# A change to a kernel

A Trainium2 kernel in raw Bass for eight cores. Each change is traced through the code before it is run; then its result is given, and at the end why.

## The inputs

From the reference program:

~~~python
D_MODEL = 2048
BATCH = 16
SEQ = 256
DEPTH = 1
DEC_BATCH = 2
DEC_SEQ = 1024
GRID_W = 64
N_DIR = 2
A_W = D_MODEL // 2
B_W = D_MODEL - A_W
DK_A = 128
DV_A = 128
H_A = A_W // DV_A
DV_B = 256
DK_B = DV_B // 2
H_B = B_W // DV_B
CONV_W = 3
CHUNK = 64
FFN = 4 * D_MODEL
EPS = 1e-6
SPLIT_SIZES = (3 * A_W, A_W, N_DIR * H_A, N_DIR * H_A,
               H_B * DK_B, H_B * DK_B, B_W, B_W, N_DIR * H_B, N_DIR * H_B)
PROJ_W = sum(SPLIT_SIZES)
def setup_inputs(seed: int = 0) -> dict:
    key = jax.random.key(seed)
    ks = jax.random.split(key, 32)
    nrm = jax.random.normal
    d = D_MODEL
    dt = jnp.exp(jax.random.uniform(ks[17], (DEPTH, N_DIR, H_A), minval=np.log(1e-3), maxval=np.log(1e-1)))
    return {
        'x_prompt': nrm(ks[0], (BATCH, SEQ, d), jnp.float32),
        'x_sample': nrm(ks[1], (DEC_BATCH, DEC_SEQ, d), jnp.float32),
        'state_delta': 0.05 * nrm(ks[2], (DEC_BATCH, DEPTH, N_DIR, H_A, DK_A, DV_A), jnp.float32),
        'state_mlstm_C': 0.1 * nrm(ks[3], (DEC_BATCH, DEPTH, N_DIR, H_B, DK_B, DV_B), jnp.float32),
        'state_mlstm_n': 0.1 * nrm(ks[4], (DEC_BATCH, DEPTH, N_DIR, H_B, DK_B), jnp.float32),
        'state_mlstm_m': 0.5 * nrm(ks[5], (DEC_BATCH, DEPTH, N_DIR, H_B), jnp.float32),
        'c': nrm(ks[6], (DEC_BATCH, d), jnp.float32),
        'c_ctx': nrm(ks[7], (d,), jnp.float32),
        'w_ada': 0.5 * d ** -0.5 * nrm(ks[8], (DEPTH, d, 6 * d), jnp.float32),
        'b_ada': 0.01 * nrm(ks[9], (DEPTH, 6 * d), jnp.float32),
        'norm_mix_pre': 1.0 + 0.05 * nrm(ks[10], (DEPTH, d), jnp.float32),
        'norm_mix_post': 1.0 + 0.05 * nrm(ks[11], (DEPTH, d), jnp.float32),
        'norm_ffn_pre': 1.0 + 0.05 * nrm(ks[12], (DEPTH, d), jnp.float32),
        'norm_ffn_post': 1.0 + 0.05 * nrm(ks[13], (DEPTH, d), jnp.float32),
        'w_in': d ** -0.5 * nrm(ks[14], (DEPTH, d, PROJ_W), jnp.float32),
        'conv_w': CONV_W ** -0.5 * nrm(ks[15], (DEPTH, 3 * A_W, CONV_W), jnp.float32),
        'a_log': jnp.log(jax.random.uniform(ks[16], (DEPTH, N_DIR, H_A), minval=1.0, maxval=16.0)),
        'dt_bias': dt + jnp.log(-jnp.expm1(-dt)),
        'norm_a': 1.0 + 0.05 * nrm(ks[18], (DEPTH, DV_A), jnp.float32),
        'mlstm_ibias': -1.0 + 0.1 * nrm(ks[19], (DEPTH, N_DIR, H_B), jnp.float32),
        'mlstm_fbias': jax.random.uniform(ks[20], (DEPTH, N_DIR, H_B), minval=3.0, maxval=6.0),
        'norm_b': 1.0 + 0.05 * nrm(ks[21], (DEPTH, DV_B), jnp.float32),
        'w_out': d ** -0.5 * nrm(ks[22], (DEPTH, d, d), jnp.float32),
        'w_ffn1': d ** -0.5 * nrm(ks[23], (DEPTH, d, FFN), jnp.float32),
        'w_ffn2': FFN ** -0.5 * nrm(ks[24], (DEPTH, FFN, d), jnp.float32),
    }
~~~

## The kernel

This version passes the check below. Parts that the changes do not touch are left out, as marked.

~~~python
import numpy as np
import concourse.bass as bass
import concourse.mybir as mybir
from concourse.bass_utils import run_bass_kernel_spmd
F32 = mybir.dt.float32
BF16 = mybir.dt.bfloat16
F32R = mybir.dt.float32r
AF = mybir.ActivationFunctionType
ALU = mybir.AluOpType
AX = mybir.AxisListType
D = 2048
KC = 16
NT = 1280
NE = 512
NO = NT - NE
NTILE = NT // 128
HOFF, HLEN = [0, 512], [512, 256]
FFN = 8192
EPS = 1e-6
BIG = 30000.0
NCORES = 8
NR = 5
QSC = float(128 ** -0.5)
NA = 64
NU = 96
CNAMES = ['ident', 'trif', 'trib', 'onesl', 'onesr', 'maskf', 'maskb', 'm01f', 'm01b']
P_COND, P_BADA, P_NRM, P_CW, P_NAB, P_FLG, P_GP, P_SM, P_MR, NPRM = 0, 32, 128, 192, 264, 267, 269, 317, 325, 328
LANE = [[0, 1, 2, 3, 4, 5, 6, 7], [8, 9, 7, 6, 5, 4, 9, 8]]
# ... lines 29 to 50 left out
def parts(kind):
    return [(512, 1024), (1024, 1280)] if kind in ('q', 'g', 'bq', 'bo0', 'bo1') else [(0, 512), (512, 1024), (1024, 1280)]
def in_row(kinds, h):
    g, at = [], 0
    for kind in kinds:
        for p, (c0, c1) in enumerate(parts(kind)):
            g.append((at // 8, at % 8, 'f%d' % (len(g) % 2), (kind, h, p)))
            at += (c1 - c0) // 128
    return g
# ... lines 60 to 81 left out
def count_fill():
    n = {'f0': 0, 'f1': 0, 'f2': 0}
    pos, bank = {}, {}
    for it in range(-1, 13):
        for s, u, b, g in fill_of(it):
            pos[g] = n[b]
            bank[g] = b
            n[b] += 1
    return pos, bank
FPOS, FBANK = count_fill()
ADA1 = 32
COL = {'q': (0, 1), 'k': (8, 1), 'v': (16, 1), 'g': (24, 1), 'bq': (32, 1), 'bk': (36, 1),
       'bv0': (40, 2), 'bv1': (41, 2), 'bo0': (48, 2), 'bo1': (49, 2)}
def steps_of(g):
    c0, c1 = parts(g[0])[g[2]]
    return (c1 - c0) // 128
def ends():
    e = {}
    for it in range(-1, 11):
        for s, u, b, g in fill_of(it):
            if g[0] in COL:
                at = 8 * (8 * it + s) + u + steps_of(g)
                e.setdefault((at // 8, at % 8), []).append(g)
    return e
ENDED = ends()
def last_uses():
    w = [('out', c, 0, (0,)) for c in range(16)] + [('out', c, 0, (1,)) for c in range(16)]
    w += [('w1', c, 0, (0,)) for c in range(8)]
    for c in range(8, 32):
        w.append(('w1', c, 0, (0, 1)))
        if c % 3 == 1:
            w.append(('w1', c // 3 - 3, 0, (1,)))
    w += [('w2', c, q, (0, 1)) for c in range(16) for q in (1, 0)]
    w += [('w1', c, 0, (0, 1)) for c in range(32, 64)]
    w += [('w2', c, q, (0, 1)) for c in range(14) for q in (2, 3)]
    return w + [('w2', c, q, (p,)) for p in (0, 1) for c in (14, 15) for q in (2, 3)]
LUSE = last_uses()
# ... lines 119 to 137 left out
WL = weight_order()
WI = {k: i for i, (k, at) in enumerate(WL)}
# ... lines 140 to 157 left out
WDONE = used_up()
def build():
    nc = bass.Bass("TRN2", target_bir_lowering=False)
    cat, offs = make_consts()
    NCF = cat.shape[1]
    def din(name, shape):
        return nc.dram_tensor(name, list(shape), F32, kind="ExternalInput").ap()
    def dout(name, shape):
        return nc.dram_tensor(name, list(shape), F32, kind="ExternalOutput").ap()
# ... lines 167 to 177 left out
    st_m = dout("st_m", [8, 5])
    scr_t = nc.dram_tensor("scr_fm", [32, NT], F32)
    scr = scr_t.ap()
    SEMS = {}
    def sem(name):
        if name not in SEMS:
            SEMS[name] = nc.alloc_semaphore(name=name)
        return SEMS[name]
    def sb(name, shape, dtype):
        return nc.alloc_sbuf_tensor(name, list(shape), dtype)
    scopes = []
    def sbs(name, shape, dtype):
        g = nc.sbuf_tensor(name, list(shape), dtype)
        h = g.__enter__()
        scopes[-1].append(g)
        return h
    def close_scope():
        for g in reversed(scopes.pop()):
            g.__exit__(None, None, None)
    PR = sb("prmt", [128, NPRM], F32)
    ONESB = sb("onesb", [128, 128], BF16)
    IDB = sb("identb", [128, 128], BF16)
    EPSC = sb("epsc", [128, 2], F32)
    WB = [sb("wb%d" % i, [128, 16, 128], BF16) for i in range(NR)]
# ... lines 202 to 209 left out
    CF = sbs("cf", [128, NCF], F32)
    hT = sbs("hT", [128, KC, NT], BF16)
    NFL = sbs("nfl", [128, 1], F32)
    CWF = sbs("cwf", [128, 2, 24], F32)
    EM0 = sbs("em0", [128, 8], F32)
    EMF = sbs("emf", [128, 40], F32)
    negA = sbs("negA", [128, 16], F32)
    EG = sbs("eg", [128, NTILE, 2, 24], F32)
    DS = sbs("ds", [128, NTILE, 104], F32)
    OSS = sbs("oss", [128, 6], F32)
    JNK = sbs("jnk", [128, 2, 256], BF16)
    scopes.append([])
    X = sbs("x", [128, KC, NT], F32)
    SQX = [sbs("sqx%d" % i, [128, NT], BF16) for i in range(2)]
    RVX = sbs("rvx", [128, NT], F32)
    close_scope()
    scopes.append([])
    GR = [sbs("graw%d" % i, [128, NO], BF16) for i in range(3)]
    OO = [sbs("oo%d" % i, [128, 6, 128], F32) for i in range(2)]
    OS = sbs("osum", [128, 6, 128], F32)
    STG = [sbs("stg%d" % i, [128, 2, 128], F32) for i in range(2)]
    CIN = [sbs("cin%d" % i, [128, 2, 257], F32) for i in range(2)]
    scopes.append([])
    RAW = [sbs("raw%d" % i, [128, NT], F32) for i in range(2)]
    Y3 = [sbs("ycv%d" % i, [128, NT], F32) for i in range(3)]
    VSB = sbs("vsb", [128, NT], BF16)
    QN = [sbs("qn0", [128, NO], BF16), None]
    KN = [sbs("kn0", [128, NT], BF16), None]
    scopes.append([])
    TZ = sbs("tz", [128, NTILE, 40], F32)
    TG = sbs("tg", [128, NTILE, 40], F32)
    GL = sbs("gl", [128, NTILE, 24], F32)
    LI = sbs("li", [128, NTILE, 8], F32)
    LBT = sbs("lbt", [128, NTILE, 2, 8], F32)
    CS = sbs("cs", [128, NTILE, 24], F32)
    TOT = sbs("tot", [128, NTILE, 2, 24], F32)
    TRX = sbs("trx", [128, NTILE, 72], F32)
    FM = sbs("fm", [32, NT], F32)
    LFT = sbs("lft", [8, NT], F32)
    LIT = sbs("lit", [8, NT], F32)
    CUM = sbs("cum", [8, NT], F32)
    VMX = sbs("vmx", [8, NT], F32)
    ONE8 = sbs("one8", [8, 256], F32)
    MX4 = sbs("mx4", [8, 5], F32)
    MF = sbs("mf", [8, 5], F32)
    EMS = sbs("ems", [8, 5], F32)
    XD = sbs("xd", [8, 8, 5], F32)
    sbs("behind_x", [128, 1280], F32)
    GW = sbs("gw", [128, KC, 48], BF16)
    close_scope()
    SA = [sbs("sa%d" % d, [128, 128], F32) for d in range(2)]
    SAb = [sbs("sab%d" % d, [128, 128], BF16) for d in range(2)]
    UU = [sbs("uu%d" % i, [128, 2, 128], F32) for i in range(2)]
    WT = [sbs("wt%d" % i, [128, 2, 128], BF16) for i in range(2)]
    ATT = [sbs("att%d" % i, [128, 2, 128], BF16) for i in range(3)]
    QG = [sbs("qg%d" % i, [128, 2, 128], BF16) for i in range(3)]
    KD = [sbs("kd%d" % i, [128, 2, 128], BF16) for i in range(3)]
    VN = [sbs("vn%d" % d, [128, 128], BF16) for d in range(2)]
    BC = [sbs("bc%d" % i, [128, 2, 2, 128], F32) for i in range(2)]
    GE = [sbs("ge%d" % i, [128, 2, 4, 128], F32) for i in range(2)]
    KQ = sbs("kkqk", [128, 2, 2, 128], F32)
    MLR = [sbs("mlr%d" % i, [128, 3, 2, 128], F32) for i in range(2)]
    CQP = [sbs("cqp%d" % i, [128, 2, 2, 128], F32) for i in range(2)]
    CHR = [sbs("chr%d" % i, [128, 2, 128], F32) for i in range(2)]
    TTB = sbs("ttb", [128, 2, 128], BF16)
    KBG = [sbs("kbg%d" % i, [128, 2, 128], BF16) for i in range(2)]
    VB = [sbs("vbt%d" % i, [128, 2, 128], BF16) for i in range(2)]
    SD = [sbs("sd%d" % i, [128, 2, 128], F32) for i in range(2)]
    QN[1] = sbs("qn1", [128, NO], BF16)
    KN[1] = sbs("kn1", [128, NT], BF16)
    KT = [sbs("kt%d" % i, [128, NTILE, 128], BF16) for i in range(2)]
    VT = [sbs("vt%d" % i, [128, NTILE, 128], BF16) for i in range(2)]
    close_scope()
    scopes.append([])
    QB = [None, None]
    KBB = [None, None]
    OG = [None, None]
    KTB = [None, None]
    VE = [None, None]
    KBF = sbs("kbf", [128, NT], F32)
    VBR = sbs("vbr", [128, 2, NT], BF16)
    for i in range(2):
        if i == 1:
            HB = [sbs("hb%d" % j, [128, 6, 256], F32) for j in range(2)]
# ... lines 294 to 298 left out
    HS = sbs("hs", [128, 6, 256], F32)
    DW = [sbs("dw%d" % i, [128, 2, 128], BF16) for i in range(2)]
    KP = [sbs("kp%d" % i, [128, 2, 128], BF16) for i in range(2)]
    TM = [sbs("tm%d" % d, [128, 2], F32) for d in range(2)]
    CN = [sbs("cn%d" % d, [128, 257], F32) for d in range(2)]
    CNb = [sbs("cnb%d" % d, [128, 264], BF16) for d in range(2)]
    STGB = [sbs("stgb%d" % i, [128, 2, 257], F32) for i in range(2)]
# ... lines 306 to 310 left out
    FT = sbs("ft", [128, KC, NO], F32)
    RTB = sbs("rtb", [128, 32, NO], BF16)
    RV = [sbs("rv%d" % p, [128, HLEN[p]], F32) for p in range(2)]
    SQT = [sbs("sqt%d" % i, [128, 512], BF16) for i in range(2)]
    RL = [sbs("rl%d" % i, [128, 512], F32) for i in range(2)]
    RLH = [sbs("rlh%d" % i, [128, 512], F32) for i in range(2)]
    close_scope()
    H2 = yT
    PS = {n: nc.alloc_psum_tensor("ps_" + n, [128, 512], F32)
          for n in ('f0', 'f1', 'f2', 'k', 'i', 'j', 's0', 's1')}
    PSD = [PS['s0'], PS['s1']]
    PDC = [PS['i'], PS['j']]
    def cf(name):
        o, n = offs[name]
        return CF[:, o:o + n]
    def par(c0, n=1):
        return PR[:, c0:c0 + n]
    def wb(i):
        return WB[i % NR]
    def rvt(h):
        return RAW[3 * h % 2]
    def sqb(h):
        return RAW[(3 * h + 1) % 2][:].bitcast(BF16)
    def par2(c0, n):
        return PR[:, c0:c0 + n].unsqueeze(2).to_broadcast([128, n, 2])
    def pcol(c0, c1, k):
        return PR[:, c0:c1].unsqueeze(1).to_broadcast([128, k, c1 - c0])
    def tiles(m):
        return (LANE[0][m % 8], LANE[1][m % 8])
    def dirs(m):
        return (0, 0 if m % 8 < 2 else 1)
    def lanes_out(m):
        return (1,) if m % 8 < 4 else (0, 1)
    def outs(d, c):
        return c if d == 1 else 8 * (c // 16) + max(0, c % 16 - 8)
    def own(t, k=1):
        return slice((t - 4) * 128, (t - 4 + k) * 128)
    def opart(p):
        return slice(HOFF[p], HOFF[p] + HLEN[p])
    def evacuated(e, g):
        e.wait_ge(sem(FBANK[g] + '_fr'), FPOS[g] + 1)
    MO = [offs['maskf'][0], offs['maskb'][0]]
    MASKS = CF[:, MO[0]:MO[0] + 768].rearrange("p (d m n) -> p d m n", d=2, m=3)
    GPS = PS['s0'][:, 0:480].rearrange("p (t n) -> p t n", t=NTILE)
    GTR = ['i', 'j', 'f2']
    ADAB = ['k', 's0', 's1', 'f2']
    def sp_first(e):
        e.dma_start(PR[:], prm).then_inc(sem('prm'), 16)
        for q in range(4):
            e.dma_start(X[:, 4 * q:4 * q + 4, :], xT[512 * q:512 * q + 512, :].rearrange("(k p) n -> p k n", p=128)
                        ).then_inc(sem('x%d' % q), 16)
        e.dma_start(CF[:], cst).then_inc(sem('cst'), 16)
    def pool_first(e):
        e.memset(ONESB[:], 1.0)
        e.memset(EPSC[:, 0:1], EPS)
        e.memset(EPSC[:, 1:2], 1.0).then_inc(sem('cons'), 1)
        for i in range(ADA1 + NR):
            if i >= NR:
                e.wait_ge(sem(WDONE[i - NR][0]), WDONE[i - NR][1])
            (kind, c), at = WL[i]
            e.dma_start(wb(i)[:].rearrange("p k n -> p (k n)"), wsrc[kind][c]).then_inc(sem('w%d' % (i % NR)), 16)
            if i == 24:
                e.dma_start(GW[:].rearrange("p k n -> p (k n)"), w_gate).then_inc(sem('gw'), 16)
# ... lines 374 to 421 left out
    def dve_first(e):
# ... lines 423 to 432 left out
        e.wait_ge(sem('cst'), 16)
        e.tensor_copy(IDB[:], cf('ident')).then_inc(sem('idb'), 1)
        e.wait_ge(sem('nega'), 1)
        e.tensor_scalar(negA[:], negA[:], -1.0, None, ALU.mult).then_inc(sem('nega2'), 1)
# ... lines 437 to 453 left out
    def sp_gates(e):
        e.wait_ge(sem('fm'), 3)
        e.dma_start(scr, FM[:]).then_inc(sem('scr'), 16)
        e.wait_ge(sem('mf'), 1)
        e.dma_start(st_m, MF[:]).then_inc(sem('st_m'), 16)
    def pe_gates(e, n, u):
        if (n, u) == (-8, 5):
# ... lines 461 to 479 left out
    def act_gates(e, n, u):
# ... lines 481 to 484 left out
        if (n, u) == (-7, 2):
            e.wait_ge(sem('g_tr'), 1)
            e.activation(FM[:, 0:512], PS['i'][0:32, :], AF.Copy).then_inc(sem('fm'), 1)
            e.activation(FM[:, 512:1024], PS['j'][0:32, :], AF.Copy).then_inc(sem('fm'), 1)
            e.activation(FM[:, 1024:1280], PS['f2'][0:32, 0:256], AF.Copy).then_inc(sem('fm'), 1)
            e.wait_ge(sem('ds'), 1)
            e.activation(EG[:].rearrange("p t c n -> p (t c n)"), TOT[:].rearrange("p t c n -> p (t c n)"), AF.Exp)
# ... lines 492 to 494 left out
            e.activation(DS[:, :, 64:88], DS[:, :, 64:88], AF.Exp)
            e.activation(DS[:, :, 96:104], DS[:, :, 96:104], AF.Exp).then_inc(sem('dse'), 1)
        if (n, u) == (-6, 2):
            e.wait_ge(sem('mf'), 1)
            e.activation(EMS[:], MF[:], AF.Exp, scale=-1.0).then_inc(sem('ems'), 1)
    def dve_gates(e, n, u):
        if (n, u) == (-8, 0):
# ... lines 502 to 509 left out
            e.scalar_tensor_tensor(TZ[:, :, 32:40], GPS[:, :, 40:48], -1.0, pcol(P_GP + 40, P_GP + 48, NTILE),
                                   ALU.mult, ALU.subtract).then_inc(sem('tz'), 1)
        if (n, u) == (-8, 3):
            e.wait_ge(sem('tg'), 3)
# ... lines 514 to 519 left out
        if (n, u) == (-8, 6):
# ... lines 521 to 541 left out
            e.tensor_tensor(DS[:, :, 16:32], CS[:, :, 0:16], LBT[:].rearrange("p t d n -> p t (d n)"), ALU.add)
            e.tensor_tensor(DS[:, :, 80:88], LI[:], CS[:, :, 16:24], ALU.subtract).then_inc(sem('ds0'), 1)
            e.wait_ge(sem('ds0'), 1)
            e.wait_ge(sem('cs'), 2)
# ... lines 546 to 577 left out
            e.wait_ge(sem('ems'), 1)
# ... lines 579 to 581 left out
        if (n, u) == (-5, 4):
            e.wait_ge(sem('g_em'), 1)
            e.tensor_copy(EMF[:], PS['k'][:, 0:40]).then_inc(sem('emf'), 1)
    SLOTS = range(-8, 102)
    WAT = {}
    for i in range(ADA1 + NR, len(WL)):
        WAT.setdefault(WL[i - NR][1], []).append(i)
    SILU = {(3, 4): ('k', 0), (3, 5): ('q', 0), (3, 6): ('g', 0), (3, 7): ('v', 0), (4, 0): ('g', 1)}
    CWI = [1, 0, 2]
    CONV = {(1, 3): (0, 0), (1, 4): (0, 1), (1, 5): (0, 2), (2, 1): (1, 0), (2, 2): (1, 1), (2, 3): (1, 2),
            (3, 3): (2, 0), (3, 4): (2, 1), (3, 5): (2, 2)}
    FILL = {}
# ... lines 594 to 596 left out
    def sp_mix(e):
        sp_gates(e)
        e.wait_ge(sem('scr'), 16)
        e.wait_ge(sem('dse'), 1)
        for n in SLOTS:
            m = n + 1
            if 0 <= m < NA:
                h = m // 8
                if m >= 2:
                    e.wait_ge(sem('ga'), m - 1)
                    e.wait_ge(sem('geb'), m - 1)
                for d in range(2):
                    src = bass.AP(scr_t, (16 * dirs(m)[d] + 8 + h) * NT + tiles(m)[d] * 128, [[0, 128], [-8 * NT, 2], [1, 128]])
                    e.dma_start(BC[m % 2][:, d], src).then_inc(sem('bc%d' % (m % 2)), 16)
            if -4 <= n < 60 and n % 8 == 4:
                h = n // 8 + 1
                if h >= 2:
                    for d in range(2):
                        e.wait_ge(sem('sd%d' % d), 16 * (h - 2) + 2 + 4 * d)
                e.dma_start(SD[h % 2][:], sdelta[:, h].rearrange("d p n -> p d n")).then_inc(sem('sdl%d' % (h % 2)), 16)
            if 60 <= n < 92 and n % 8 == 4:
                b = n // 8 - 7
                if b >= 2:
# ... lines 620 to 635 left out
    def pool_mix(e):
        for n in SLOTS:
            it, s = n // 8, n % 8
            h = it + 1
            for u in range(8):
# ... lines 641 to 647 left out
                    e.wait_ge(sem('slu'), 3 * h + 2)
                    e.tensor_tensor(sqb(h)[:, 0:NO], Y3[1][:, NE:NT], Y3[1][:, NE:NT], ALU.mult).then_inc(sem('sq'), 1)
                if 0 <= n < NA and u == 3:
                    p = n % 2
                    if n >= 2:
                        e.wait_ge(sem('j_ev'), 6 * (n - 2) + 1)
                    e.wait_ge(sem('kq_sb'), n + 1)
                    e.wait_ge(sem('gea'), n + 1)
                    e.tensor_tensor(MLR[p][:, 0].bitcast(F32R), KQ[:, 0], GE[p][:, :, 0, :], ALU.mult).then_inc(sem('m'), 1)
                    e.tensor_tensor(MLR[p][:, 1].bitcast(F32R), KQ[:, 0], GE[p][:, :, 1, :], ALU.mult)
                    idb = cf('ident').unsqueeze(1).to_broadcast([128, 2, 128])
                    e.tensor_tensor(MLR[p][:, 2].bitcast(F32R), idb, MLR[p][:, 0], ALU.subtract
                                    )._wait_ge(sem('m'), n + 1).then_inc(sem('mlr'), 1)
                if 0 <= n < NA and u == 5:
                    hh, ts = n // 8, tiles(n)
                    if n >= 3:
                        e.wait_ge(sem('kv0'), 2 * (n - 2))
                        e.wait_ge(sem('kv1'), 2 * (n - 2))
                    e.wait_ge(sem('geb'), n + 1)
                    e.wait_ge(sem('qn'), hh + 1)
                    for d in lanes_out(n):
                        ins = e.tensor_tensor(QG[n % 3][:, d, :], QN[hh % 2][:, own(ts[d])], GE[n % 2][:, d, 3, :], ALU.mult)
                    ins.then_inc(sem('qg'), 1)
                for i in WAT.get((n, u), []):
# ... lines 672 to 763 left out
    def pe_mix(e):
        e.wait_ge(sem('idb'), 1)
        e.wait_ge(sem('mod1'), 4)
        for n in SLOTS:
            if n == -2:
                e.wait_ge(sem('emf'), 1)
                e.wait_ge(sem('dse'), 1)
                e.wait_ge(sem('scr'), 16)
                e.wait_ge(sem('st_m'), 16)
            for u in range(8):
                pe_gates(e, n, u)
                m, ci = n - 2, u // 4
                if 0 <= m < NA and u % 4 == 0:
                    c = 2 * m + ci
                    if ci == 0:
                        e.wait_ge(sem('j_ev'), 6 * m + 6)
                    for d in range(2):
                        e.wait_ge(sem('sd%d' % d), c + 1)
                        e.matmul(PSD[d][:, 0:128], WT[m % 2][:, d, :], SAb[d][:], start=True, stop=True
                                 ).then_inc(sem('ws%d' % d), 1)
                if 0 <= m < NA and u % 4 == 2:
                    c = 2 * m + ci
                    if ci == 0:
                        e.wait_ge(sem('qg'), m + 1)
                        e.wait_ge(sem('ak'), m + 1)
                    for d in range(2):
                        ch = ci if dirs(m)[d] == 0 else 1 - ci
# ... lines 791 to 816 left out
                                 ).then_inc(sem('dc%d' % d), 1)
                m, k = n - 1, u + 1
                if 0 <= m < NA and k <= 6:
                    p = m % 2
                    if k == 1:
                        e.wait_ge(sem('mlr'), m + 1)
                        if m >= 1:
                            e.wait_ge(sem('i_ev'), 6 * m)
                        P, Q = MLR[p][:, 0], MLR[p][:, 1]
                    else:
                        e.wait_ge(sem('i_ev'), 6 * m + k - 1)
                        P, Q = CQP[(k - 1) % 2][:, 1], CQP[(k - 1) % 2][:, 0]
                    R = MLR[p][:, 2] if k == 2 else CHR[(k - 1) % 2][:]
# ... lines 830 to 839 left out
                    if k >= 2:
                        if k > 2 or m >= 1:
                            e.wait_ge(sem('j_ev'), 6 * m + k - 2)
                        for d in range(2):
                            ins = e.matmul(PS['j'][:, d * 128:d * 128 + 128], Q[:, d, :].bitcast(F32R), R[:, d, :].bitcast(F32R),
                                           start=True, stop=True)
                        ins.then_inc(sem('j_mm'), 1)
                if 0 <= m < NA and k == 7:
                    p = m % 2
                    e.wait_ge(sem('kbv'), m + 1)
                    e.wait_ge(sem('i_ev'), 6 * m + 5)
                    e.wait_ge(sem('j_ev'), 6 * m + 5)
                    for d in range(2):
                        ins = e.matmul(PS['i'][:, d * 128:d * 128 + 128], TTB[:, d, :], VB[p][:, d, :], start=True, stop=True)
                    ins.then_inc(sem('i_mm'), 1)
                    for d in range(2):
                        ins = e.matmul(PS['j'][:, d * 128:d * 128 + 128], KBG[p][:, d, :], TTB[:, d, :], start=True, stop=True)
                    ins.then_inc(sem('j_mm'), 1)
                if 0 <= n < NA and u == 1:
                    h, ts = n // 8, tiles(n)
                    if n >= 1:
                        e.wait_ge(sem('kq_sb'), n)
                    e.wait_ge(sem('kn'), h + 1)
                    e.wait_ge(sem('qn'), h + 1)
                    for d in range(2):
                        tk = slice(ts[d] * 128, ts[d] * 128 + 128)
                        ins = e.matmul(PS['k'][:, d * 128:d * 128 + 128], KN[h % 2][:, tk], KN[h % 2][:, tk], start=True, stop=True)
                    for d in lanes_out(n):
                        tk = slice(ts[d] * 128, ts[d] * 128 + 128)
                        ins = e.matmul(PS['k'][:, 256 + d * 128:384 + d * 128], KN[h % 2][:, tk], QN[h % 2][:, own(ts[d])],
                                       start=True, stop=True)
                    ins.then_inc(sem('kq_ps'), 1)
                m = n - 1
                if NA <= m < NU and u == 1:
                    b, ts = m // 8 - 8, tiles(m)
                    if m == NA:
                        e.wait_ge(sem('kq_sb'), NA)
                    else:
                        e.wait_ge(sem('dw'), m - NA)
                    e.wait_ge(sem('kbb'), b + 1)
                    evacuated(e, ('bq', b, 0))
                    evacuated(e, ('bq', b, 1))
                    for d in lanes_out(m):
                        tk = slice(ts[d] * 128, ts[d] * 128 + 128)
                        ins = e.matmul(PS['k'][:, d * 128:d * 128 + 128], KBB[b % 2][:, tk], QB[b % 2][:, own(ts[d])], start=True, stop=True)
                    ins.then_inc(sem('kq_ps'), 1)
                pe_fill(e, n, u)
    def act_mix(e):
        def evac_wait(g):
            e.wait_ge(sem(FBANK[g] + '_ps'), FPOS[g] + 1)
        for n in SLOTS:
# ... lines 891 to 893 left out
            for u in range(8):
# ... lines 895 to 900 left out
                if 0 <= m < NA and k == 7:
                    if m >= 2:
                        for d in range(2):
                            e.wait_ge(sem('vn%d' % d), 2 * (m - 2) + 2)
                    e.activation(UU[m % 2][:], PS['i'][:, 0:256].rearrange("p (d n) -> p d n", d=2), AF.Copy
                                 )._wait_ge(sem('i_mm'), 6 * m + 6).then_inc(sem('i_ev'), 1)
                if 0 <= n < NA:
                    p, hh, ts = n % 2, n // 8, tiles(n)
                    if u == 1:
                        e.wait_ge(sem('ga'), n + 1)
                        for d in range(2):
                            cl = dirs(n)[d] * 8 + hh
                            e.activation(GE[p][:, d, 0, :], GE[p][:, d, 0, :], AF.Exp, bias=DS[:, ts[d], cl:cl + 1])
                            ins = e.activation(GE[p][:, d, 1, :], GE[p][:, d, 1, :], AF.Exp, bias=DS[:, ts[d], 16 + cl:17 + cl], scale=-1.0)
                        ins.then_inc(sem('gea'), 1)
                    if u == 2:
                        if n >= 1:
                            e.wait_ge(sem('mlr'), n)
                            e.wait_ge(sem('ak'), n)
                        if len(lanes_out(n)) == 2:
                            e.activation(KQ[:].rearrange("p a d n -> p (a d n)"), PS['k'][:], AF.Copy
                                         )._wait_ge(sem('kq_ps'), n + 1).then_inc(sem('kq_sb'), 1)
                        else:
                            e.wait_ge(sem('kq_ps'), n + 1)
                            e.activation(KQ[:, 0].rearrange("p d n -> p (d n)"), PS['k'][:, 0:256], AF.Copy)
                            e.activation(KQ[:, 1, 1, :], PS['k'][:, 384:512], AF.Copy).then_inc(sem('kq_sb'), 1)
                    if u == 3:
                        if n >= 2:
                            e.wait_ge(sem('qg'), n - 1)
                        d0 = lanes_out(n)[0]
                        e.activation(GE[p][:, d0:2, 3, :], BC[p][:, d0:2, 1, :], AF.Exp)
                        for d in lanes_out(n):
                            cl = dirs(n)[d] * 8 + hh
                            ins = e.activation(GE[p][:, d, 2, :], GE[p][:, d, 2, :], AF.Exp, bias=DS[:, ts[d], cl:cl + 1])
                        ins.then_inc(sem('geb'), 1)
                    if u == 4:
# ... lines 937 to 970 left out
                for g in ENDED.get((n, u), []):
# ... lines 972 to 974 left out
                    if kind in ('k', 'q', 'v'):
# ... lines 976 to 982 left out
                        evac_wait(g)
                        e.activation(RAW[j % 2][:, c0:c1], ps[:, 0:c1 - c0], AF.Copy).then_inc(sem(FBANK[g] + '_fr'), 1)
                if h <= 7 and (s, u) in ((1, 2), (2, 0), (3, 2)):
                    i = s - 1
# ... lines 987 to 995 left out
                    cw = P_CW + 24 + CWI[i] * 8 + h
                    e.activation(Y3[i][:, c0:NT], RAW[(3 * h + i) % 2][:, c0:NT], AF.Copy, scale=PR[:, cw:cw + 1]).then_inc(sem('ctr'), 1)
                if h <= 7 and (s, u) in SILU:
                    kind, p = SILU[(s, u)]
# ... lines 1000 to 1029 left out
                if h <= 7 and (s, u) in ((6, 2), (6, 3)):
# ... lines 1031 to 1034 left out
                    e.activation(VT[h % 2][:, 5 * (u - 2):5 * (u - 2) + 5, :].rearrange("p t n -> p (t n)"),
                                 PS[FBANK[g]][:].bitcast(BF16)[:, 0:640], AF.Copy).then_inc(sem(FBANK[g] + '_fr'), 1)
                if 1 <= it <= 8 and s == 2 and u in (1, 3):
                    if u == 1:
# ... lines 1039 to 1047 left out
                for g in ENDED.get((n, u), []):
# ... lines 1049 to 1052 left out
                    if kind in ('bv0', 'bv1'):
                        evac_wait(g)
                        if gb >= 1 and kind == 'bv0' and p == 0:
                            for i in range(4):
                                e.wait_ge(sem(FBANK[('btv', gb - 1, i)] + '_ps'), FPOS[('btv', gb - 1, i)] + 1)
                        e.activation(VBR[:, int(kind[2]), c0:c1], ps, AF.Copy).then_inc(fr, 1)
                    elif kind == 'bq':
                        evac_wait(g)
                        if gb >= 2:
                            e.wait_ge(sem('nd0'), 8 * (gb - 1))
                            e.wait_ge(sem('nd1'), 16 * (gb - 1))
                        e.activation(QB[gb % 2][:, opart(p)], ps, AF.Copy, scale=QSC).then_inc(fr, 1)
                    elif kind in ('bo0', 'bo1'):
                        evac_wait(g)
# ... lines 1067 to 1069 left out
                if 0 <= b <= 3:
                    if s == 1 and u == 4:
                        if b >= 2:
                            e.wait_ge(sem('kq_ps'), NA + 8 * (b - 1))
                        for p in range(3):
                            evacuated(e, ('bk', b, p))
                        if b == 1:
                            e.wait_ge(sem('qg'), NA)
                        e.activation(KBB[b % 2][:], KBF[:], AF.Copy).then_inc(sem('kbb'), 1)
                    if s == 6 and u == 1:
                        og = OG[b % 2][:].rearrange("p j n -> p (j n)")
# ... lines 1081 to 1106 left out
    def dve_mix(e):
        def evac_wait(g):
            e.wait_ge(sem(FBANK[g] + '_ps'), FPOS[g] + 1)
        for n in SLOTS:
            it, s = n // 8, n % 8
            h, b = it + 1, it - 7
            for u in range(8):
                dve_gates(e, n, u)
                if (n, u) == (0, 0):
                    e.wait_ge(sem('sdl0'), 16)
                    e.tensor_copy(SAb[0][:], SD[0][:, 0, :]).then_inc(sem('sd0'), 1)
# ... lines 1118 to 1218 left out
                if 0 <= m < NA and k <= 6:
                    if k >= 2:
                        e.wait_ge(sem('j_mm'), 6 * m + k - 1)
                        ps = PS['j'][:, 0:256].rearrange("p (d n) -> p d n", d=2)
                        R = MLR[m % 2][:, 2] if k == 2 else CHR[(k - 1) % 2][:]
                        dst = CHR[k % 2][:].bitcast(F32R) if k <= 5 else TTB[:]
                        e.tensor_tensor(dst, R, ps, ALU.add).then_inc(sem('j_ev'), 1)
                if 0 <= m < NA and k == 7:
                    if m >= 2:
                        e.wait_ge(sem('ws0'), 2 * (m - 2) + 2)
                        e.wait_ge(sem('ws1'), 2 * (m - 2) + 2)
                    e.tensor_copy(WT[m % 2][:], PS['j'][:, 0:256].rearrange("p (d n) -> p d n", d=2)
                                  )._wait_ge(sem('j_mm'), 6 * m + 6).then_inc(sem('j_ev'), 1)
                if 0 <= n < NA:
                    p, hh, ts = n % 2, n // 8, tiles(n)
                    if u == 0:
                        if n >= 2:
                            e.wait_ge(sem('mlr'), n - 1)
                            e.wait_ge(sem('ak'), n - 1)
                        e.wait_ge(sem('bc%d' % p), 32 * (n // 2 + 1))
                        mk = MASKS if n % 8 >= 2 else MASKS[:, 0].unsqueeze(1).to_broadcast([128, 2, 3, 128])
                        e.tensor_tensor(GE[p][:, :, 0, :], BC[p][:, :, 0, :], mk[:, :, 0, :], ALU.add)
                        e.tensor_tensor(GE[p][:, :, 1:3, :], BC[p][:, :, 1, :].unsqueeze(2).to_broadcast([128, 2, 2, 128]),
                                        mk[:, :, 1:3, :], ALU.add).then_inc(sem('ga'), 1)
                    if u == 4:
                        for i in range(2):
                            evacuated(e, ('tk', hh, i))
                        if n >= 3:
                            e.wait_ge(sem('kv0'), 2 * (n - 2))
                            e.wait_ge(sem('kv1'), 2 * (n - 2))
                        for d in range(2):
                            cl = 64 + dirs(n)[d] * 8 + hh
                            e.tensor_scalar(KD[n % 3][:, d, :], KT[hh % 2][:, ts[d], :], DS[:, ts[d], cl:cl + 1], None, ALU.mult)
                        e.wait_ge(sem('kq_sb'), n + 1)
                        d0 = lanes_out(n)[0]
                        e.tensor_tensor(ATT[n % 3][:, d0:2, :], KQ[:, 1, d0:2, :], GE[p][:, d0:2, 2, :], ALU.mult
                                        )._wait_ge(sem('geb'), n + 1).then_inc(sem('ak'), 1)
                m = n - 1
                if NA <= m < NU and u == 2:
                    bb, ts = m // 8 - 8, tiles(m)
                    if m >= NA + 2:
                        if outs(0, 2 * (m - NA - 2) + 2) >= 1:
                            e.wait_ge(sem('nd0'), outs(0, 2 * (m - NA - 2) + 2))
                        e.wait_ge(sem('nd1'), 2 * (m - NA - 2) + 2)
                    e.wait_ge(sem('kq_ps'), m + 1)
                    for d in lanes_out(m):
                        cl = 80 + dirs(m)[d] * 4 + bb
                        ins = e.scalar_tensor_tensor(DW[m % 2][:, d, :], PS['k'][:, d * 128:d * 128 + 128], DS[:, ts[d], cl:cl + 1],
# ... lines 1267 to 1293 left out
                if h <= 7 and s == 5 and u == 4:
                    if h >= 2:
                        e.wait_ge(sem('kq_ps'), 8 * (h - 1))
                    e.tensor_tensor(KN[h % 2][:], Y3[0][:], rvt(h)[:], ALU.mult)._wait_ge(sem('rv'), 2 * h + 1).then_inc(sem('kn'), 1)
                if h <= 7 and (s, u) in ((6, 5), (6, 6)):
# ... lines 1299 to 1377 left out
    BK = ['f0', 'f1', 'f2', 's0', 's1']
    GRP = {}
    LASTN = {}
# ... lines 1381 to 1391 left out
    RTN = {x: i + 1 for i, x in enumerate(W1SEQ)}
    def need_rt(c0, p):
        return max(RTN[(c, p)] for c in range(c0, c0 + 16))
    def sp_ffn(e):
# ... lines 1396 to 1405 left out
        e.wait_ge(sem('ys'), 512)
        e.wait_ge(sem('st_m'), 16)
        e.wait_ge(sem('std0'), 512)
        e.wait_ge(sem('std1'), 512)
        e.wait_ge(sem('stc0'), 256)
        e.wait_ge(sem('stc1'), 256)
    def pool_ffn(e):
        for i in WAT[(10 ** 6, 0)]:
            e.wait_ge(sem(WDONE[i - NR][0]), WDONE[i - NR][1])
            key = WL[i][0]
            e.dma_start(wb(i)[:].rearrange("p k n -> p (k n)"), wsrc[key[0]][key[1]]).then_inc(sem('w%d' % (i % NR)), 16)
    def pe_ffn(e):
        sq = [0]
        def norm_part(bank, c, p):
            e.wait_ge(sem('sqf'), sq[0] + 1)
            e.matmul(PS[bank][:, 0:HLEN[p]], ONESB[:], SQT[sq[0] % 2][:, 0:HLEN[p]], start=c == 0, stop=c == 15).then_inc(sem('pn'), 1)
            sq[0] += 1
# ... lines 1423 to 1476 left out
    FNORM = {}
# ... lines 1478 to 1482 left out
        def square(src, p, s1, v1):
            if sq[0] >= 2:
                e.wait_ge(sem('pn'), sq[0] - 1)
            e.activation(SQT[sq[0] % 2][:, 0:HLEN[p]], src, AF.Square)._wait_ge(s1, v1).then_inc(sem('sqf'), 1)
            sq[0] += 1
        rms_n = [0]
        def rms(bank, p):
            rms_n[0] += 1
            e.wait_ge(sem('pn'), sq[0])
            e.activation(RV[p][:], PS[bank][:, 0:HLEN[p]], AF.Ln, scale=1.0 / D, bias=EPSC[:, 0:1]).then_inc(sem('rvd'), 1)
            e.activation(RV[p][:], RV[p][:], AF.Exp, scale=-0.5)._wait_ge(sem('rvd'), rms_n[0]).then_inc(sem('rvf'), 1)
        def h2(c, p):
            e.activation(H2[:, c, opart(p)], RLH[c % 2][:, 0:HLEN[p]], AF.Identity, scale=a2[:, c, p:p + 1], bias=modT[:, 48 + c, p:p + 1]
                         )._wait_ge(sem('rlx'), 16 * p + c + 1).then_inc(sem('h2'), 1)
        def out_square(c, p):
            j, before = GRP[('out', c, 0, p)]
            square(FT[:, c, opart(p)], p, sem('e%d' % j), before + 1)
# ... lines 1500 to 1535 left out
        def bank(g):
            return PS[BK[GRP[g][0]]][:, 0:HLEN[g[3]]]
        def evac(c, p):
            g = ('out', c, 0, p)
            e.tensor_copy(FT[:, c, opart(p)], bank(g))._wait_ge(sem('w_done'), LASTN[g]).then_inc(sem('e%d' % GRP[g][0]), 1)
        def x1_part(c, p):
            e.tensor_tensor(FT[:, c, opart(p)], FT[:, c, opart(p)], RV[p][:], ALU.mult).then_inc(sem('mixn'), 1)
            e.scalar_tensor_tensor(X1[:, c, opart(p)], FT[:, c, opart(p)], g1p[:, c, p:p + 1], X1[:, c, opart(p)], ALU.mult, ALU.add
                                   )._wait_ge(sem('mixn'), 16 * p + c + 1).then_inc(sem('x1d'), 1)
        def h2_part(c, p):
            if p + c >= 2:
                e.wait_ge(sem('h2'), 16 * p + c - 1)
            e.tensor_tensor(RLH[c % 2][:, 0:HLEN[p]], X1[:, c, opart(p)], RV[p][:], ALU.mult).then_inc(sem('rlx'), 1)
        def squares(n1):
            c, p = W1SEQ[n1]
            j, before = GRP[('w1', c, 0, p)]
            e.wait_ge(sem('e%d' % j), before + 1)
            r = RL[n1 % 2][:, 0:HLEN[p]]
            e.tensor_tensor(RTB[:, c % 32, opart(p)], r, r, ALU.mult).then_inc(sem('rt'), 1)
        def w2_evac(c, hs, p):
            g = ('w2', c, hs, p)
            dst = FT[:, c, opart(p)]
            e.wait_ge(sem('w_done'), LASTN[g])
            if hs == 0:
                e.tensor_copy(dst, bank(g)).then_inc(sem('e%d' % GRP[g][0]), 1)
            else:
                e.tensor_tensor(dst, dst, bank(g), ALU.add).then_inc(sem('e%d' % GRP[g][0]), 1)
        def last_part(c, p):
            e.tensor_tensor(FT[:, c, opart(p)], FT[:, c, opart(p)], RV[p][:], ALU.mult).then_inc(sem('ftn'), 1)
            e.scalar_tensor_tensor(FT[:, c, opart(p)], FT[:, c, opart(p)], g2p[:, c, p:p + 1], X1[:, c, opart(p)], ALU.mult, ALU.add
                                   )._wait_ge(sem('ftn'), 16 * p + c + 1).then_inc(sem('ft'), 1)
# ... lines 1567 to 1612 left out
        def _(e):
            sp_first(e)
            sp_mix(e)
            sp_ffn(e)
        @block.scalar
        def _(e):
            act_first(e)
            act_mix(e)
            act_ffn(e)
        @block.vector
        def _(e):
            dve_first(e)
            dve_mix(e)
            dve_ffn(e)
        @block.gpsimd
        def _(e):
            pool_first(e)
            pool_mix(e)
            pool_ffn(e)
        @block.tensor
        def _(e):
            pe_first(e)
            pe_mix(e)
            pe_ffn(e)
    return nc
PROMPT_SEQS = [[0], [1], [2], [3], [4, 5, 6], [7, 8, 9], [10, 11, 12], [13, 14, 15]]
def backwards(core):
    return core in (0, 2)
def turn(v, n):
    return np.concatenate([v[..., n:2 * n], v[..., 0:n]], axis=-1)
def pack(w):
    n = w.shape[1] // 128
    return np.ascontiguousarray(w.reshape(KC, 128, n, 128).transpose(2, 1, 0, 3)).reshape(n, 128, 2048)
def cols(v):
    return v.reshape(-1, 128).T
# ... lines 1648 to 1680 left out
    for core in range(NCORES):
# ... lines 1682 to 1708 left out
_CACHE = {}
# ... lines 1710 to 1725 left out
    for core in range(NCORES):
# ... lines 1727 to 1744 left out
~~~

## The check

Each version is built for the chip and then run in the instruction-level simulator with its race detector on. The run must end, and the outputs must be finite and agree with the reference within bounds. A version can fail by a data race, a semaphore race, a deadlock, NaN or inf, wrong values, a read of memory that it has not written, or a refusal by the build. The simulator fills memory that was never written with NaN and refuses most reads of bytes that still belong to an earlier tile.

## Change 1, to the kernel above

~~~diff
--- before.py
+++ after.py
@@ -267,7 +267,6 @@
     VN = [sbs("vn%d" % d, [128, 128], BF16) for d in range(2)]
     BC = [sbs("bc%d" % i, [128, 2, 2, 128], F32) for i in range(2)]
     GE = [sbs("ge%d" % i, [128, 2, 4, 128], F32) for i in range(2)]
-    KQ = sbs("kkqk", [128, 2, 2, 128], F32)
     MLR = [sbs("mlr%d" % i, [128, 3, 2, 128], F32) for i in range(2)]
     CQP = [sbs("cqp%d" % i, [128, 2, 2, 128], F32) for i in range(2)]
     CHR = [sbs("chr%d" % i, [128, 2, 128], F32) for i in range(2)]
@@ -351,6 +350,7 @@
         e.wait_ge(sem(FBANK[g] + '_fr'), FPOS[g] + 1)
     MO = [offs['maskf'][0], offs['maskb'][0]]
     MASKS = CF[:, MO[0]:MO[0] + 768].rearrange("p (d m n) -> p d m n", d=2, m=3)
+    PKQ = PS['k'][:].rearrange("p (a d n) -> p a d n", a=2, d=2)
     GPS = PS['s0'][:, 0:480].rearrange("p (t n) -> p t n", t=NTILE)
     GTR = ['i', 'j', 'f2']
     ADAB = ['k', 's0', 's1', 'f2']
@@ -608,8 +608,10 @@
                 for d in range(2):
                     src = bass.AP(scr_t, (16 * dirs(m)[d] + 8 + h) * NT + tiles(m)[d] * 128, [[0, 128], [-8 * NT, 2], [1, 128]])
                     e.dma_start(BC[m % 2][:, d], src).then_inc(sem('bc%d' % (m % 2)), 16)
-            if -4 <= n < 60 and n % 8 == 4:
+            if n == -2 or (0 <= n < 60 and n % 8 == 4):
                 h = n // 8 + 1
+                if h == 0:
+                    e.wait_ge(sem('st_m'), 16)
                 if h >= 2:
                     for d in range(2):
                         e.wait_ge(sem('sd%d' % d), 16 * (h - 2) + 2 + 4 * d)
@@ -651,13 +653,9 @@
                     p = n % 2
                     if n >= 2:
                         e.wait_ge(sem('j_ev'), 6 * (n - 2) + 1)
-                    e.wait_ge(sem('kq_sb'), n + 1)
-                    e.wait_ge(sem('gea'), n + 1)
-                    e.tensor_tensor(MLR[p][:, 0].bitcast(F32R), KQ[:, 0], GE[p][:, :, 0, :], ALU.mult).then_inc(sem('m'), 1)
-                    e.tensor_tensor(MLR[p][:, 1].bitcast(F32R), KQ[:, 0], GE[p][:, :, 1, :], ALU.mult)
+                    e.wait_ge(sem('m'), n + 1)
                     idb = cf('ident').unsqueeze(1).to_broadcast([128, 2, 128])
-                    e.tensor_tensor(MLR[p][:, 2].bitcast(F32R), idb, MLR[p][:, 0], ALU.subtract
-                                    )._wait_ge(sem('m'), n + 1).then_inc(sem('mlr'), 1)
+                    e.tensor_tensor(MLR[p][:, 2].bitcast(F32R), idb, MLR[p][:, 0], ALU.subtract).then_inc(sem('mlr'), 1)
                 if 0 <= n < NA and u == 5:
                     hh, ts = n // 8, tiles(n)
                     if n >= 3:
@@ -820,6 +818,7 @@
                     p = m % 2
                     if k == 1:
                         e.wait_ge(sem('mlr'), m + 1)
+                        e.wait_ge(sem('lm'), m + 1)
                         if m >= 1:
                             e.wait_ge(sem('i_ev'), 6 * m)
                         P, Q = MLR[p][:, 0], MLR[p][:, 1]
@@ -858,7 +857,8 @@
                 if 0 <= n < NA and u == 1:
                     h, ts = n // 8, tiles(n)
                     if n >= 1:
-                        e.wait_ge(sem('kq_sb'), n)
+                        e.wait_ge(sem('ak'), n)
+                        e.wait_ge(sem('lm'), n)
                     e.wait_ge(sem('kn'), h + 1)
                     e.wait_ge(sem('qn'), h + 1)
                     for d in range(2):
@@ -873,7 +873,7 @@
                 if NA <= m < NU and u == 1:
                     b, ts = m // 8 - 8, tiles(m)
                     if m == NA:
-                        e.wait_ge(sem('kq_sb'), NA)
+                        e.wait_ge(sem('ak'), NA)
                     else:
                         e.wait_ge(sem('dw'), m - NA)
                     e.wait_ge(sem('kbb'), b + 1)
@@ -913,17 +913,6 @@
                             e.activation(GE[p][:, d, 0, :], GE[p][:, d, 0, :], AF.Exp, bias=DS[:, ts[d], cl:cl + 1])
                             ins = e.activation(GE[p][:, d, 1, :], GE[p][:, d, 1, :], AF.Exp, bias=DS[:, ts[d], 16 + cl:17 + cl], scale=-1.0)
                         ins.then_inc(sem('gea'), 1)
-                    if u == 2:
-                        if n >= 1:
-                            e.wait_ge(sem('mlr'), n)
-                            e.wait_ge(sem('ak'), n)
-                        if len(lanes_out(n)) == 2:
-                            e.activation(KQ[:].rearrange("p a d n -> p (a d n)"), PS['k'][:], AF.Copy
-                                         )._wait_ge(sem('kq_ps'), n + 1).then_inc(sem('kq_sb'), 1)
-                        else:
-                            e.wait_ge(sem('kq_ps'), n + 1)
-                            e.activation(KQ[:, 0].rearrange("p d n -> p (d n)"), PS['k'][:, 0:256], AF.Copy)
-                            e.activation(KQ[:, 1, 1, :], PS['k'][:, 384:512], AF.Copy).then_inc(sem('kq_sb'), 1)
                     if u == 3:
                         if n >= 2:
                             e.wait_ge(sem('qg'), n - 1)
@@ -1240,6 +1229,14 @@
                         e.tensor_tensor(GE[p][:, :, 0, :], BC[p][:, :, 0, :], mk[:, :, 0, :], ALU.add)
                         e.tensor_tensor(GE[p][:, :, 1:3, :], BC[p][:, :, 1, :].unsqueeze(2).to_broadcast([128, 2, 2, 128]),
                                         mk[:, :, 1:3, :], ALU.add).then_inc(sem('ga'), 1)
+                    if u == 2:
+                        if n >= 2:
+                            e.wait_ge(sem('j_ev'), 6 * (n - 2) + 1)
+                            e.wait_ge(sem('mlr'), n - 1)
+                        e.wait_ge(sem('gea'), n + 1)
+                        e.wait_ge(sem('kq_ps'), n + 1)
+                        e.tensor_tensor(MLR[p][:, 0].bitcast(F32R), PKQ[:, 0], GE[p][:, :, 0, :], ALU.mult).then_inc(sem('m'), 1)
+                        e.tensor_tensor(MLR[p][:, 1].bitcast(F32R), PKQ[:, 0], GE[p][:, :, 1, :], ALU.mult).then_inc(sem('lm'), 1)
                     if u == 4:
                         for i in range(2):
                             evacuated(e, ('tk', hh, i))
@@ -1249,9 +1246,8 @@
                         for d in range(2):
                             cl = 64 + dirs(n)[d] * 8 + hh
                             e.tensor_scalar(KD[n % 3][:, d, :], KT[hh % 2][:, ts[d], :], DS[:, ts[d], cl:cl + 1], None, ALU.mult)
-                        e.wait_ge(sem('kq_sb'), n + 1)
                         d0 = lanes_out(n)[0]
-                        e.tensor_tensor(ATT[n % 3][:, d0:2, :], KQ[:, 1, d0:2, :], GE[p][:, d0:2, 2, :], ALU.mult
+                        e.tensor_tensor(ATT[n % 3][:, d0:2, :], PKQ[:, 1, d0:2, :], GE[p][:, d0:2, 2, :], ALU.mult
                                         )._wait_ge(sem('geb'), n + 1).then_inc(sem('ak'), 1)
                 m = n - 1
                 if NA <= m < NU and u == 2:
~~~

### Trace

1. Hunks, in order.
   - `KQ` is deleted: `[128, 2, 2, 128]` F32, 2048 bytes per partition. Every later tile of that scope moves.
   - `PKQ` is a 4-D view of PSUM bank `k`.
   - `sp_mix`: the first `SD` load moves from n = -4 to n = -2 and gains a wait on `st_m`.
   - `pool_mix` u = 3: two products go and a wait on `m` comes; the subtraction stays.
   - `pe_mix`: `lm` is added before k = 1. The wait on `kq_sb` before bank `k` is rewritten becomes `ak` and `lm`, and at m = NA becomes `ak`.
   - `act_mix` u = 2: the evacuation of bank `k` goes.
   - `dve_mix` u = 2: two products come, incrementing `m` and `lm`. At u = 4, ATT reads `PKQ`.

2. The mask products. DVE at n = 0, u = 2 waits `gea` 1 and `kq_ps` 1, then writes MLR[0][:, 0] (`m` 1) and MLR[0][:, 1] (`lm` 1). Pool at u = 3 waits `m` 1 and writes plane 2 (`mlr` 1). PE in slot 1, k = 1, waits `mlr` 1 and `lm` 1. Both planes are therefore covered, including plane 1, which Pool no longer produces. Each DVE product has one PSUM operand and one SBUF operand. The Trainium skill (PSUM page) allows at most one tensor input from PSUM, so the operands are legal. The outputs are 4-byte SBUF.

3. Is MLR overwritten too soon? At n = 2, DVE rewrites MLR[0] after `j_ev` 1 and `mlr` 1. `j_ev` 1 is the k = 2 addition for m = 0. It follows the PE product with j_mm 1, which PE issues behind its k = 1 products, and the TensorE page says matmuls complete in program order. `mlr` 1 covers the read by Pool of plane 0. At n = 63 the values are 6·61+1 = 367 and 62. That closes.

4. Is GE planes 0 and 1 overwritten while a product reads it? The u = 0 write at n = 2 waits `mlr` 1 and `ak` 1. `mlr` 1 follows `m` 1. The plane 1 product (`lm` 1) precedes, on the same DVE queue, the ATT operation that posts `ak` 1. The PSUM page calls the VectorE queue strict FIFO, so that earlier read lies ahead. That closes.

5. Bank `k`. PE at n = 1 waits `ak` 1 and `lm` 1 before rewriting; these are the last readers of the bank for n = 0. At n = NA, `ak` 64 stands behind `lm` 64 on the DVE queue. For n = 0 the bank was last read by the EMF copy, and PE waits `emf` at n = -2. With lanes_out = (1,), columns 256..383 are not rewritten; ATT takes `d0:2` with d0 = 1, so that block is not read, and the mask products read only columns 0..255. ACT no longer touches the bank in this phase in the printed lines. No collision appears.

6. Does a cycle appear? DVE u = 0 posts `ga`; ACT u = 1 posts `gea`; PE u = 1 posts `kq_ps`, needing `ak` n and `lm` n from the slot before; DVE u = 2 posts `m`; Pool posts `mlr`. DVE at u = 2 also runs the k = 3 addition for m = n - 1, whose PE product sits at u = 2 behind the `kq_ps` one and needs nothing from this slot's products. The first and middle trips move forward, and no cycle is found.

7. Layout, as the deleted tile moves everything after `GE` down 2048 bytes. Both the gate scope (TZ onwards) and the later scope (SA onwards) start at the same base, because `close_scope()` frees the former first. Offsets from that base in bytes per partition, gate scope: TZ 0, TG 1600, GL 3200, LI 4160, LBT 4480, CS 5120, TOT 6080, TRX 8000, FM 10880, LFT 16000, LIT 21120, CUM 26240, VMX 31360, ONE8 36480, MX4 37504. MF, EMS and XD follow, reaching about 37760, even with small padding. Then comes `behind_x`, 5120 bytes, and then GW.

8. Later scope: SA 0, SAb 1024, UU 1536, WT 3584, ATT 4608, QG 6144, KD 7680, VN 9216, BC 9728, GE 13824, MLR 22016 (was 24064), CQP 28160, CHR 32256, TTB 34304, KBG 34816, VB 35840, SD[0] 36864 to 37888, SD[1] 37888 to 38912. Before the change SD[0] held 38912 to 39936, inside the unused `behind_x`. Now SD[0] lies on the tail of ONE8 and on all of MX4, MF, EMS and XD. The margins are over a hundred bytes, so padding does not alter this.

9. What orders the SD[0] load behind the users of those tiles? SP executes, in order, `fm` 3, the scr DMA, `mf` 1, the st_m DMA, `scr` 16, `dse` 1. Slots -8 to -3 do nothing here: `0 <= m` fails and the SD condition is false. At n = -2, h = -2 // 8 + 1 = 0, so SP waits `st_m` 16 and issues `e.dma_start(SD[h % 2][:], ...)`. The remaining hidden block, as printed, opens under `60 <= n < 92` and stands behind this load, so it adds no wait before it at n = -2.

10. Test of `st_m` as guard. It proves that the DMA reading MF has finished. Other users are `e.activation(EMS[:], MF[:], AF.Exp, scale=-1.0)` on ACT at (-6, 2), which waits only `mf` 1 and posts `ems`, and the DVE block behind `e.wait_ge(sem('ems'), 1)`, whose body is left out. `dse` comes from ACT at (-7, 2), ahead of the EMS activation, so it says nothing of it. `fm` and `mf` precede it too, and `scr` comes from the DMA that SP issues behind `fm` 3. SP waits neither `ems`, `g_em` nor `emf`.
   The load can write the bytes of MF while ACT reads them, and the bytes of EMS while ACT writes or a later consumer reads. Nothing orders the accesses.

11. Could the PE gate at n = -2, with `emf`, close it? That gate holds PE only; SP does not wait for a PE increment before this load. The consumer of SD[0], DVE at (0, 0), waits `sdl0`, which orders the load before its use, not after EMS. The suspicion stands. A late load may give right numbers in a run, but the pair is still unordered on every schedule.

12. Other shifted tiles, briefly. SD[1] is first loaded at n = 4, inside `behind_x`. BC and GE do not move. MLR now lies over LFT, LIT and CUM, and its first write follows `kq_ps` 1, behind the PE wait on `emf`. KN[1] spans 40448 to 43008 and meets the start of GW; its h = 1 write comes long after the gate products. These do not come before the finding.

13. Weighing: the PSUM rework is ordered. The fault is the relocated SD[0]: its DMA is ordered behind the MF store only, not behind the EMS activation that reads MF and writes EMS. Corrupted EMS values are a possible consequence, dependent on timing; the unordered SBUF access is there on every schedule. The forecast is that the race detector reports a data race on SBUF between the SP load of SD[0] and the gate-phase work on MF, EMS or XD.

Verdict before the run: it fails with a data race (chance of passing: 6 in 100).

### Result

The version failed with a data race.

~~~text
RaceCondition: Single-core race (core 0)
WRITE(sd0) without proper synchronization with prior op READ(mf) which is Activation instruction #51, but this WRITE is only synchronized with Activation instructions through #47. The current op is SDMA packets on HWDGE queue of SP (qSPDynamicHW) engines 0,1,2,3,4,5,6,7,8,9,10,11,12,13,14,15 (#8 on engine 0).
Prior Instruction I-696 : ACT Activation out=[dt.float32@ems_set:[[5, 8], [1, 5]]] in=[dt.float32@mf_set:[[5, 8], [1, 5]], 0, -1, 0] func=ActivationFunctionType.Exp  update:S[ems]++1
Current Instruction I-59 :  SP DMACopy out=[dt.float32@sd0_set:[[256, 128], [128, 2], [1, 128]]] in=[dt.float32@sdelta_set:[[128, 128], [131072, 2], [1, 128]]] queue=qSPDynamicHW mode=Copy oob_is_err=True cce_op=AluOpType.bypass single_packet=False ant_dge_precooked=True  update:S[sdl0]+=16
~~~

## Trying a fix

Steps 9 and 10 found it: the message's write of `sd0` is I-59, the read of `mf` is I-696, Activation #51, and SP's knowledge ends at #47. The load must wait `emf` 1, which also covers the `EMS` and `XD` consumers; `st_m` still covers the store of `MF`.

~~~diff
--- before.py
+++ after.py
@@ -613,4 +613,5 @@
                 if h == 0:
                     e.wait_ge(sem('st_m'), 16)
+                    e.wait_ge(sem('emf'), 1)
                 if h >= 2:
                     for d in range(2):
~~~

`emf` comes from DVE after `g_em` and, earlier in its queue, after `ems`, so the load follows the `EMS` activation and likely the PE reads of `XD`. PE already waits for it at n = -2, and nothing printed before it needs the SD load, so a deadlock is unlikely. The remaining risk is another shifted tile: `KT[0]` now meets `GW`, and `VB` meets `ONE8`, both probably ordered through PE. Chance of passing: 88 in 100.

The patched version passed the check.

The run confirms that no race, deadlock or wrong value remains in the simulator; it was not run on a chip. That `emf` also covers the reads of `XD`, and that `KT[0]` and `VB` are ordered through PE, rests on left-out lines, and the run does not show these one by one. The patch cures the fault: `emf` puts the load behind the read of `MF`. It gives up the load's overlap with the last gate work. Padding where `KQ` stood would also separate the bytes, at the cost of the freed space.

## Why change 1 failed

The rule, from the code and message: a DMA may overwrite bytes only after every earlier user of them is ordered before it, and a wait for one reader, here the store behind `st_m`, orders another only where that one is itself ordered before it. Before the change `SD[0]` fell inside `behind_x`, whose handle no line keeps, so no gate-phase access met it there.

On a chip (not run) the engines are unsynchronized, and the Trainium skill's architecture page calls unsynced access to one memory a real hazard. A load landing first would make ACT read state data as `MF`.

The trace in hindsight. The forecast was right, by the right cause. Steps 7 to 10 decided it.

One false step: step 12, "MLR now lies over LFT, LIT and CUM". `MLR` spans 22016–28160, while `LFT` ends at 21120, so of these it covers only `LIT` and `CUM`. Step 5 also has a slip: the wait it places "At n = NA" stands under `if m == NA:` with `m = n - 1`, so it comes at n = 65.

The write of `EMS` in step 10 is the output of the same instruction, I-696, and by the layout its bytes also lie under `SD[0]`. The hazard on its later consumer is only likely, since the message names only the read of `MF` and that consumer's body is left out. The patched version still has the overlap, with `emf` ordering it. Its pass agrees with what the trace found for bank `k`, for the simulator only.

To carry over. When a tile is deleted from a stacked scope, recompute which earlier scope's tiles each shifted tile now covers, and check that any early DMA into it waits for every earlier reader and writer of those bytes, not only for one store.
